# A change to a kernel

A Trainium2 kernel in raw Bass for eight cores. Each change is traced through the code before it is run; then its result is given, and at the end why.

## The reference

~~~python
import jax, jax.numpy as jnp
from jax import lax
import numpy as np
D_MODEL = 2048
BATCH = 2
SEQ = 8192
DEPTH = 2
N_MIXERS = 2
CONV_WIDTH = 3
CHUNK = 128
SG_GROUPS = 8
SG_WIDTH = D_MODEL
D_FF = 5632
RMS_EPS = 1e-5
N_A = (DEPTH + 1) // 2
N_B = DEPTH // 2
kernel_name = "hybrid_shortconv_spatialgate_convffn"
def rmsnorm(x, g):
    xf = x.astype(jnp.float32)
    inv = lax.rsqrt(jnp.mean(xf * xf, axis=-1, keepdims=True) + RMS_EPS)
    return (xf * inv).astype(x.dtype) * g
def causal_dwconv3(x, w):
    s = x.shape[1]
    xp = jnp.pad(x, ((0, 0), (CONV_WIDTH - 1, 0), (0, 0)))
    return xp[:, :s] * w[0] + xp[:, 1:s + 1] * w[1] + xp[:, 2:s + 2] * w[2]
def short_conv_mixer(h, w_in, w_conv, w_out):
    bcx = jnp.einsum('bsd,de->bse', h, w_in)
    gb, gc, xs = jnp.split(bcx, 3, axis=-1)
    y = gb * causal_dwconv3(gc * xs, w_conv)
    return jnp.einsum('bsd,de->bse', y, w_out)
def spatial_gating_mixer(h, w_in, v_norm, w_s, b_s, w_out):
    bsz, s, _ = h.shape
    z = jax.nn.gelu(jnp.einsum('bsd,de->bse', h, w_in))
    u, v = jnp.split(z, 2, axis=-1)
    v = rmsnorm(v, v_norm)
    n_chunks = s // CHUNK
    vr = v.reshape(bsz, n_chunks, CHUNK, SG_GROUPS, SG_WIDTH // SG_GROUPS)
    mask = jnp.tril(jnp.ones((CHUNK, CHUNK), dtype=w_s.dtype))
    ws = w_s * mask
    mixed = jnp.einsum('hts,bnshc->bnthc', ws, vr) + b_s.T[None, None, :, :, None]
    gate = mixed.reshape(bsz, s, SG_WIDTH)
    return jnp.einsum('bsd,de->bse', u * gate, w_out)
def conv_ffn(h, w_up, conv_w, conv_b, w_down):
    up = jnp.einsum('bsd,df->bsf', h, w_up)
    up = causal_dwconv3(up, conv_w) + conv_b
    g, a = jnp.split(up, 2, axis=-1)
    return jnp.einsum('bsf,fd->bsd', jax.nn.silu(g) * a, w_down)
def setup_inputs(seed: int = 0) -> dict:
    key = jax.random.key(seed)
    ks = jax.random.split(key, 20)
    f32 = jnp.float32
    D = D_MODEL
    def nrm(k, shape, scale):
        return jax.random.normal(k, shape, f32) * scale
    def gain(k, shape):
        return 1.0 + 0.02 * jax.random.normal(k, shape, f32)
    return {
        "x": nrm(ks[0], (BATCH, SEQ, D), 1.0),
        "a_norm": gain(ks[1], (N_A, D)),
        "a_in": nrm(ks[2], (N_A, D, 3 * D), D ** -0.5),
        "a_conv": nrm(ks[3], (N_A, CONV_WIDTH, D), CONV_WIDTH ** -0.5),
        "a_out": nrm(ks[4], (N_A, D, D), D ** -0.5),
        "b_norm": gain(ks[5], (N_B, D)),
        "b_in": nrm(ks[6], (N_B, D, 2 * SG_WIDTH), D ** -0.5),
        "b_vnorm": gain(ks[7], (N_B, SG_WIDTH)),
        "b_ws": nrm(ks[8], (N_B, SG_GROUPS, CHUNK, CHUNK), CHUNK ** -0.5),
        "b_bs": gain(ks[9], (N_B, SG_GROUPS, CHUNK)),
        "b_out": nrm(ks[10], (N_B, SG_WIDTH, D), SG_WIDTH ** -0.5),
        "f_norm": gain(ks[11], (DEPTH, D)),
        "f_up": nrm(ks[12], (DEPTH, D, 2 * D_FF), D ** -0.5),
        "f_conv_w": nrm(ks[13], (DEPTH, CONV_WIDTH, 2 * D_FF), CONV_WIDTH ** -0.5),
        "f_conv_b": nrm(ks[14], (DEPTH, 2 * D_FF), 0.01),
        "f_down": nrm(ks[15], (DEPTH, D_FF, D), D_FF ** -0.5),
        "final_norm": gain(ks[16], (D,)),
    }
def reference(x, a_norm, a_in, a_conv, a_out, b_norm, b_in, b_vnorm, b_ws, b_bs, b_out,
              f_norm, f_up, f_conv_w, f_conv_b, f_down, final_norm):
    for i in range(DEPTH):
        j = i // N_MIXERS
        if i % N_MIXERS == 0:
            h = rmsnorm(x, a_norm[j])
            x = x + short_conv_mixer(h, a_in[j], a_conv[j], a_out[j])
        else:
            h = rmsnorm(x, b_norm[j])
            x = x + spatial_gating_mixer(h, b_in[j], b_vnorm[j], b_ws[j], b_bs[j], b_out[j])
        h = rmsnorm(x, f_norm[i])
        x = x + conv_ffn(h, f_up[i], f_conv_w[i], f_conv_b[i], f_down[i])
    return rmsnorm(x, final_norm)
~~~

## The kernel

This version passes the check below. Parts that the changes do not touch are left out, as marked.

~~~python
from collections import deque
from contextlib import ExitStack
import numpy as np
import concourse.bass as bass
import concourse.mybir as mybir
from concourse.bass_utils import run_bass_kernel_spmd
F32 = mybir.dt.float32
BF16 = mybir.dt.bfloat16
AF = mybir.ActivationFunctionType
ALU = mybir.AluOpType
D = 2048
DFF = 5632
NCH = 16
NFC = 44
NQ = 22
# ... lines 16 to 23 left out
N = 344
NN = 342
# ... lines 26 to 29 left out
G_A, G_F0, G_B, G_F1, G_FIN, VN = 0, 16, 32, 48, 64, 80
# ... lines 31 to 35 left out
class Sched:
# ... lines 37 to 44 left out
    def need(self, eng, tok):
# ... lines 46 to 48 left out
        if self.waited[eng].get(sem, 0) >= val:
            return
        self.waited[eng][sem] = val
        self.streams[eng].append(("wait", sem, val))
    def op(self, eng, fn, reads=(), writes=(), dma=False):
        best = {}
        for k in reads:
            t = self.last_w.get(k)
            if t is not None and best.get(t[0], (0, 0))[1] < t[1]:
                best[t[0]] = t
        for k in writes:
            t = self.last_w.get(k)
            if t is not None and best.get(t[0], (0, 0))[1] < t[1]:
                best[t[0]] = t
            for t in self.readers.get(k, {}).values():
                if best.get(t[0], (0, 0))[1] < t[1]:
                    best[t[0]] = t
        if dma:
            i = self.dma_next[eng]
            self.dma_next[eng] = i + 1 if i + 1 < NSP[eng][1] else NSP[eng][0]
            if self.dma_val[i]:
                t = (f"d{i}", self.dma_val[i], "dma")
                if best.get(t[0], (0, 0))[1] < t[1]:
                    best[t[0]] = t
        for t in best.values():
            self.need(eng, t)
        if not dma:
            self.cnt[eng] += 1
            tok = ("e_" + eng, self.cnt[eng], eng)
            inc = 1
        else:
            self.dma_val[i] += 16
            tok = (f"d{i}", self.dma_val[i], "dma")
            inc = 16
        self.streams[eng].append(("op", fn, tok[0], inc))
        for k in writes:
            self.last_w[k] = tok
            self.readers[k] = {}
        for k in reads:
            self.readers.setdefault(k, {})[tok[0]] = tok
        return tok
class Mem:
    def __init__(self, nc, S):
        self.nc, self.S, self.live, self.n = nc, S, [], 0
    def new(self, name, off, cols, dt, gran):
        return Buf(self, name, off, cols, dt, gran)
class Buf:
    def __init__(self, M, name, off, cols, dt, gran):
# ... lines 97 to 103 left out
        S = M.S
# ... lines 105 to 129 left out
        M.live = keep + [self]
    def __getitem__(self, ix):
        return self.t[ix]
    def k(self, c0, c1):
        return [(self.id, i) for i in range(c0 // self.gran, (c1 - 1) // self.gran + 1)]
def build_program():
    nc = bass.Bass("TRN2", target_bir_lowering=False)
    S = Sched()
    M = Mem(nc, S)
    es = ExitStack()
    def dram(name, shape, kind="ExternalInput", dt=F32):
        return nc.dram_tensor(name, shape, dt, kind=kind).ap()
    xh = dram("xh", [128, NCH, L])
    xa = dram("xa", [128, NCH * L])
    cst_d = dram("cst", [128, NCST])
    bsb_d = dram("bsb", [128, 1024])
    wst_d = dram("wst", [128, 1024])
    wmask_d = dram("wmask", [128, 1024])
    a_in_d = dram("a_in", [16, 128, 6144])
    a_out_d = dram("a_out", [8, 128, 4096])
    f_up_d = dram("f_up", [2 * NQ * 2, 128, 4096])
    f_dn_d = dram("f_dn", [2 * NCH, 128, 5632])
    b_u_d = dram("b_u", [8, 128, 4096])
    b_v_d = dram("b_v", [8, 128, 4096])
    b_o_d = dram("b_o", [8, 128, 4096])
    out_d = dram("out", [128, NCH, TOK], kind="ExternalOutput")
# ... lines 156 to 161 stand in the diff
    ps = es.enter_context(nc.psum_tensor("ps", [128, 4096], F32))
    rr = {"bank": 0}
    def nbank():
        b = rr["bank"]
        rr["bank"] = (b + 1) % 8
        return b
    def pk(b):
# ... lines 169 to 174 left out
    R = M.new("R", 3936, 2056, F32, 2)
    A0 = 12160
    ones16 = M.new("onesb", A0 + 129344, 128, BF16, 128)
    S.op("sp", lambda e: e.dma_start(out=cst[:, :], in_=cst_d), writes=cst.k(0, NCST), dma=True)
    S.op("dve", lambda e: e.memset(ones32[:, :], 1.0), writes=ones32.k(0, 128))
    S.op("dve", lambda e: e.memset(ones16[:, :], 1.0), writes=ones16.k(0, 128))
    S.op("dve", lambda e: e.memset(epsb[:, :], EPS), writes=epsb.k(0, 1))
    CK = cst.k(0, 1)
    def cc(col):
        return cst[:, col:col + 1]
    def mm(bank, n, pairs, reads, start=True, stop=True, col0=0):
# ... lines 186 to 193 left out
    def load(buf, c0, c1, src, reads=(), eng="sp", view=None):
        o = buf[:, c0:c1] if view is None else view
        S.op(eng, lambda e: e.dma_start(out=o, in_=src), reads=list(reads), writes=buf.k(c0, c1), dma=True)
    def store(dst, buf, c0, c1, writes, view=None, eng="sp"):
        i = buf[:, c0:c1] if view is None else view
        S.op(eng, lambda e: e.dma_start(out=dst, in_=i), reads=buf.k(c0, c1), writes=list(writes), dma=True)
    def cast(dst, src, key):
        S.op("pool", lambda e: e.dma_start(out=dst, in_=src), writes=[key], dma=True)
    def act(out, in_, func, reads, writes, **kw):
        S.op("act", lambda e: e.activation(out=out, in_=in_, func=func, **kw), reads=reads, writes=writes)
    def tt(eng, out, a, b, op, reads, writes):
        S.op(eng, lambda e: e.tensor_tensor(out=out, in0=a, in1=b, op=op), reads=reads, writes=writes)
    def stt(out, a, scalar, b, op0, op1, reads, writes):
        S.op("dve", lambda e: e.scalar_tensor_tensor(out=out, in0=a, scalar=scalar, in1=b, op0=op0, op1=op1),
             reads=reads, writes=writes)
    def rstd_of(bank, n, t0):
        act(R[:, t0:t0 + n], bk(bank, 0, n), AF.Sqrt, [pk(bank)] + epsb.k(0, 1), R.k(t0, t0 + n),
            scale=1.0 / D, bias=epsb[:, 0:1])
        S.op("dve", lambda e: e.reciprocal(out=R[:, t0:t0 + n], in_=R[:, t0:t0 + n]),
             reads=R.k(t0, t0 + n), writes=R.k(t0, t0 + n))
# ... lines 214 to 257 left out
    def a_xload(w, eng="sp"):
        t0, t1 = AX[w]
# ... lines 260 to 267 left out
        load(s, 0, 6144, a_in_d[j], eng="pool")
# ... lines 269 to 271 left out
    def a_norm(w):
        t0, t1 = AX[w]
# ... lines 274 to 280 left out
        def sqb(g):
# ... lines 282 to 284 left out
            for c in range(4 * g, 4 * g + 4):
                r = st[c]
                S.op("pe", lambda e, r=r, c=c: e.matmul(bk(b, 0, n), ones16[:, :], r[:, 0:n], start=(c == 0), stop=(c == NCH - 1)),
                     reads=r.k(0, n) + ones16.k(0, 128), writes=[pk(b)])
# ... lines 289 to 301 left out
    bg = deque()
    def ahead(loads, works, depth):
        def first():
            for f in loads[:depth]:
                f()
# ... lines 307 to 311 left out
    def pump(n):
        while n > 0 and bg:
            bg.popleft()()
            n -= 1
    ytile = {}
    def a_unit(j, w, each=None, fine=False):
        t0, n = AWIN[w]
        n2 = n + 2
        c0 = t0 - 2
        p, wi = w // 2, w % 2
        if (p, j) not in ytile:
            ytile[p, j] = M.new("y", Y0 + p * YT + j * YS, 2 * n, BF16, n)
        bks = [nbank() for _ in range(3)]
        bgb, bgc, bxs = bks
        s = wload[j]
        hr = [k for c in range(NCH) for k in hAk(c, c0, c0 + n2)]
        if fine:
            for kk in range(NCH):
                for part, b in enumerate(bks):
                    S.op("pe", lambda e, part=part, b=b, kk=kk: e.matmul(
                        bk(b, 0, n2), s[:, (part * 16 + kk) * 128:(part * 16 + kk + 1) * 128], hA[:, kk * L + c0:kk * L + c0 + n2],
                        start=(kk == 0), stop=(kk == NCH - 1)), reads=s.k(0, 1) + hAk(kk, c0, c0 + n2), writes=[pk(b)])
        else:
            for part in (2, 1, 0):
                b = bks[part]
# ... lines 337 to 343 stand in the diff
        tt("dve", t2[:, 0:n2], bk(bgc, 0, n2), t1[:, 0:n2], ALU.mult, [pk(bgc)] + tk[0], tk[1])
        act(t3[:, 0:n], t2[:, 2:n2], AF.Identity, tk[1] + CK, tk[2], scale=cc(AC + j * 3 + 2))
        for tap in (1, 0):
            stt(t3[:, 0:n], t2[:, tap:tap + n], cc(AC + j * 3 + tap), t3[:, 0:n], ALU.mult, ALU.add, tk[1] + tk[2] + CK, tk[2])
        yb = ytile[p, j]
        o = wi * n
        tt("dve", yb[:, o:o + n], bk(bgb, 2, n2), t3[:, 0:n], ALU.mult, [pk(bgb)] + tk[2], yb.k(o, o + n))
# ... lines 351 to 359 left out
    a_unit(0, 0, fine=True)
# ... lines 361 to 363 left out
    a_unit(1, 0)
    for f in sqs[2:] + hs:
        f()
    todo = deque()
    def each(k):
        for _ in range(k):
            if todo:
                todo.popleft()()
    for w in range(1, 6):
        a_xload(w + 2) if w + 2 < 6 else None
        if w + 1 < 6:
# ... lines 375 to 381 stand in the diff
    PZ = A0 + 77056
    wo = []
    def wo_place(i):
        wo.append(M.new("wo", PZ + (2 - i) * 8192, 4096, BF16, 4096))
        load(wo[i], 0, 4096, wo_d[i], reads=[("wo", i)], eng="act")
    for j in range(3, NCH):
        if j == NCH - 1:
            wo_place(0)
            wo_place(1)
        for w in range(6):
            a_unit(j, w)
        if j + 3 < NCH:
# ... lines 394 to 403 stand in the diff
        def blk(b, kk):
            return hp[:, (b * 8 + kk) * N:(b * 8 + kk + 1) * N]
        def bkey(b, kk):
            return hp.k((b * 8 + kk) * N, (b * 8 + kk + 1) * N)
        hv = hp[:, 0:56 * N].rearrange("p (b k n) -> p b k n", k=8, n=N)
        got = {}
        def fetch(kk):
            for c in (kk, kk + 8):
# ... lines 412 to 436 stand in the diff
        a, b = tiles[T]
        n = b - a
        cs = [2 * cp + ci for cp in cps for ci in range(2)]
        pend = {}
        rr["bank"] = (rr["bank"] + 1) // 2 * 2 % 8
        same = wins[0][1] == wins[1][1]
        xd = len(xb) - 2
        def xload(c):
            q = ring("xb", xb)
            load(q, 0, n, xs_d[si][:, c, a:b], reads=xkeys(si, c, a, b))
            pend[c] = q
        for i in range(xd):
            xload(cs[i])
        for i, c in enumerate(cs):
            if i % 2 == 0:
                s, done = get_w(c // 2)
            if i + xd < NCH:
                xload(cs[i + xd])
# ... lines 455 to 457 left out
            for (w0, wn, rd, rk) in wins:
                bb = nbank()
                bbs.append(bb)
                mm(bb, wn, [(s[:, (ci * 16 + kk) * 128:(ci * 16 + kk + 1) * 128], rd(kk)) for kk in range(NCH)],
                   s.k(0, 1) + [k for kk in range(NCH) for k in rk(kk)])
            if i == 0:
                while late:
                    late.pop(0)()
            if same:
# ... lines 467 to 469 left out
                tt("dve", xv, xv, ps[:, bb * 512:bb * 512 + 1024].rearrange("p (b c) -> p b c", c=512)[:, :, 0:wn], ALU.add,
                   xc.k(0, n) + [pk(bb), pk(bb + 1)], xc.k(0, n))
            for (w0, wn, rd, rk), bb in [] if same else zip(wins, bbs):
                o = w0 - a
                tt("dve", xc[:, o:o + wn], xc[:, o:o + wn], bk(bb, 0, wn), ALU.add, xc.k(0, n) + [pk(bb)], xc.k(0, n))
            stat_add(i == 0, xc[:, 0:n], xc.k(0, n), n, sq, acc)
            store(xs_d[si + 1][:, c, a:b], xc, 0, n, [("x", si + 1, T, c)], eng="act")
            if i % 2 == 1:
                done()
# ... lines 479 to 501 stand in the diff
    fup = {}
    def fup_h(p):
        fup["h", p] = M.new("h", A0 + p * 38528, 56 * N, BF16, N)
# ... lines 505 to 513 stand in the diff
        o = ZT + 16512
        fup["S"] = {}
        for i, nm in enumerate(("s1", "s4", "s5", "c21", "c12", "X")):
            fup["S"][nm] = M.new(nm, o + i * 1376, N, F32, N)
        fup["mo"] = [M.new("mo", o + 8256 + i * 2752, 4 * NN, BF16, 2 * NN) for i in range(2)]
    def wcomb(slot, stg, w):
        def b(i):
            return slot[:, i * w:(i + 1) * w]
        def kk(i):
            return slot.k(i * w, (i + 1) * w)
        b12, k12 = stg[:, 0:w], stg.k(0, w)
        b21, k21 = stg[:, w:2 * w], stg.k(w, 2 * w)
        todo = []
        for o, u, uk, v, vk, op in ((4, b21, k21, b(0), kk(0), ALU.subtract), (2, b(0), kk(0), b(1), kk(1), ALU.add), (6, b21, k21, b(1), kk(1), ALU.add),
# ... lines 528 to 538 stand in the diff
        def __init__(self, l, n, q, ty, p):
            self.l, self.n, self.q, self.ty, self.p = l, n, q, ty, p
            self.slot, self.hp = fup["wA"][(2 * q + ty) % 2], fup["h", p]
            b0 = 4 * (n % 2)
            self.bA, self.bB, self.bC, self.bD = b0, b0 + 1, b0 + 2, b0 + 3
            i = q % 11
            self.j = 22 * (q // 11) + i
            if ty == 0:
                self.T = fup["Tg"][2 * p:2 * p + 2]
            else:
                k = fmul["s"] = (fmul["s"] + 1) % 2
                self.T = fup["Ta"][2 * k:2 * k + 2]
        def prod(self, bank, wb, hb, start):
            slot, hp = self.slot, self.hp
            mm(bank, N, [(slot[:, wb * 1024 + kk * 128:wb * 1024 + (kk + 1) * 128], hp[:, (hb * 8 + kk) * N:(hb * 8 + kk + 1) * N]) for kk in range(8)],
               slot.k(wb * 1024, wb * 1024 + 1024) + hp.k(hb * 8 * N, (hb + 1) * 8 * N), start, True)
        def copy(self, nm, bank):
            q = fup["S"][nm]
            act(q[:, :], bk(bank, 0, N), AF.Copy, [pk(bank)], q.k(0, N))
        def comb(self, o, a, b, op):
            o, a, b = [fup["S"][i] for i in (o, a, b)]
            tt("pool", o[:, :], a[:, :], b[:, :], op, a.k(0, N) + b.k(0, N), o.k(0, N))
# ... lines 561 to 563 left out
        def view(self, jj):
            bb = self.bA if jj == 0 else self.bC
            T = self.T[jj]
            return (T, T[:, 0:684].rearrange("p (b c) -> p b c", c=NN), self.j + 11 * jj + NFC * self.ty,
                    ps[:, bb * 512:bb * 512 + 1024].rearrange("p (b c) -> p b c", c=512), [pk(bb), pk(bb + 1)])
        def tap(self, jj):
            T, Tv, ch, v, k = self.view(jj)
            act(Tv, v[:, :, 2:N], AF.Identity, k + CK, T.k(0, 1), scale=cc(FW[self.l] + ch * 3 + 2), bias=cc(FB[self.l] + ch))
        def taps(self, jj):
            T, Tv, ch, v, k = self.view(jj)
            for t in (1, 0):
                stt(Tv, v[:, :, t:t + NN], cc(FW[self.l] + ch * 3 + t), Tv, ALU.mult, ALU.add, k + T.k(0, 1) + CK, T.k(0, 1))
        def silu(self, jj):
            if self.ty == 0:
                T = self.T[jj]
                act(T[:, 0:684], T[:, 0:684], AF.Silu, T.k(0, 1), T.k(0, 1))
    def up_mult(s):
        mo = fup["mo"][fmul["n"] % 2]
        fmul["n"] += 1
        for jj in range(2):
            Tg, Ta = fup["Tg"][2 * s.p + jj], s.T[jj]
            tt("pool", mo[:, jj * 684:(jj + 1) * 684], Tg[:, 0:684], Ta[:, 0:684], ALU.mult, Tg.k(0, 1) + Ta.k(0, 684), mo.k(jj * 684, (jj + 1) * 684))
        for jj in range(2):
            j = s.j + 11 * jj
            store(mq_d[s.p][:, j, :], mo, jj * 684, (jj + 1) * 684, [("m", s.p, j)])
    def f_up(l, hook, casts):
# ... lines 590 to 596 stand in the diff
                sets += [(q, ty, p) for ty in range(2) for p in range(3)]
        left = {}
        for (q, ty, p) in sets:
            left[2 * q + ty] = left.get(2 * q + ty, 0) + 1
        loaded = 2
        todo = deque()
        prev = prev2 = None
        for idx, (q, ty, p) in enumerate(sets):
            u = 2 * q + ty
            s = Set(l, idx, q, ty, p)
            s.prod(s.bB, 4, 3, True)
            s.copy("s4", s.bB)
            if prev:
                prev.into(prev.bD, "X")
            s.prod(s.bA, 2, 4, True)
            if prev:
                prev.tap(1)
            s.copy("s1", s.bA)
# ... lines 615 to 620 stand in the diff
            while late:
                rr["bank"] = 6
                late.pop(0)()
            s.copy("s5", s.bC)
            s.comb("s4", "s4", "s5", ALU.subtract)
# ... lines 626 to 631 stand in the diff
            if prev:
                prev.silu(1)
# ... lines 634 to 649 stand in the diff
                loaded += 1
            if left[u] == 0 and casts:
                cast(*casts.pop(0))
            hook(len(sets) - 1 - idx)
        prev.into(prev.bD, "X")
        prev.tap(1)
        prev.taps(0)
        prev.silu(0)
        if prev2.ty == 1:
# ... lines 659 to 663 left out
    MROW = 2 * NN
    MB = 60192
    WDN = A0 + 120384
    def m_piece(p, h):
        off = A0 + MB * (p % 2) + (38304 if h else 0)
# ... lines 669 to 702 left out
    def f_down(l, si, after, last_x=None):
        xbs = [M.new("xb", A0 + 154176 + i * 2752, 684, F32, 684) for i in range(3)]
        sq = M.new("sq", A0 + 162432, 684, F32, 684)
# ... lines 706 to 718 left out
        for n in range(NS):
# ... lines 720 to 722 left out
            for h in range(2):
                if n == 0 and h == 0:
                    for cut in ((0, 28), (28, 42), (42, 44)):
                        js = order[cut[0]:cut[1]]
                        rk = []
                        for j in js:
                            mb = fdn["m", p, 1 if j >= 28 else 0]
                            rk += mb.k((j - (28 if j >= 28 else 0)) * MROW, (j - (28 if j >= 28 else 0)) * MROW + 1)
                        def fn(e, js=js, w=w, b=b, rows=[m_row(0, j, 0, NN) for j in js]):
                            ins = None
                            for j, r in zip(js, rows):
                                ins = e.matmul(bk(b, 0, NN), w[:, j * 128:(j + 1) * 128], r, start=(j == 0), stop=(j == 43))
                            return ins
                        S.op("pe", fn, reads=rk + w.k(0, 1), writes=[pk(b)])
                else:
                    mm(b + h, NN, [(w[:, j * 128:(j + 1) * 128], m_row(p, j, h * NN, (h + 1) * NN)) for j in range(NFC)], w.k(0, 1) + m_keys(p))
            if n + 1 < NS:
                xload(n + 1)
            while late:
                rr["bank"] = 2 * ((n + 2) % 4)
                late.pop(0)()
            acc = accs[p % 2]
            X = xbuf[n]
            xk = X.k(0, 684)
            xv = X[:, 0:684].rearrange("p (b c) -> p b c", c=NN)
            tt("dve", xv, xv, ps[:, b * 512:b * 512 + 1024].rearrange("p (b c) -> p b c", c=512)[:, :, 0:NN], ALU.add,
               xk + [pk(b), pk(b + 1)], xk)
# ... lines 750 to 755 stand in the diff
            if c == NCH - 1:
                late.append(lambda acc=acc, p=p: (stat_fin(acc, 684, FS[p]), after(p, -1)))
                if p == 2 and last_x is not None:
                    rr["bank"] = 2 * ((n + 2) % 4)
                    late.pop(0)()
            if p < 2 and c == 3:
                for h in range(2):
                    m_piece(p + 1, h)
                    rows = (0, 7, 14, 21, 28) if h == 0 else (28, 36, 44)
                    for r0, r1 in zip(rows, rows[1:]):
# ... lines 766 to 809 stand in the diff
        n = (b - a) // 2
        wins = [(a + wi * n, n, (lambda kk, wi=wi, n=n, T=T: ytile[T, kk][:, wi * n:wi * n + n]),
                 (lambda kk, wi=wi, n=n, T=T: ytile[T, kk].k(wi * n, wi * n + n))) for wi in range(2)]
        proj(T, AT, seq[8 * T:8 * T + 8], wo_get, 0, xb, sq, accs[T % 2], wins, a_after)
    pump(1000)
    bst = {}
    def b_h(T, place, xlb, si=2):
        t0, t1 = BT[T]
        n = t1 - t0
        hb = M.new("hB", place, NCH * 768, BF16, 768)
        bst["h", T] = hb
        got = {}
        def fetch(c):
            b = got[c] = ring("bxl", xlb)
            load(b, 0, n, xs_d[si][:, c, t0:t1], reads=xkeys(si, c, t0, t1))
        def f(c):
            b = got[c]
            for (u0, u1) in ((0, 384), (384, n)):
                stt(hb[:, c * 768 + u0:c * 768 + u1], b[:, u0:u1], cc(G_B + c), R[:, t0 + u0:t0 + u1], ALU.mult, ALU.mult,
                    b.k(0, n) + R.k(t0 + u0, t0 + u1) + CK, hb.k(c * 768, c * 768 + 768))
            if T == 2:
                S.op("dve", lambda e: e.memset(hb[:, c * 768 + n:c * 768 + 768], 0.0), writes=hb.k(c * 768, c * 768 + 768))
        return ahead([lambda c=c: fetch(c) for c in range(NCH)], [lambda c=c: f(c) for c in range(NCH)], len(xlb))
    def b_first():
        wb = [M.new("wb", A0 + 87680 + i * 8192, 4096, BF16, 4096) for i in range(3)]
        order = []
        for T in range(3):
            order += list(range(24))
        st = {"n": 0}
        def wnext():
# ... lines 840 to 844 left out
            load(s, 0, 4096, wb_d[order[i]], reads=[("wb", order[i])], eng="act")
# ... lines 846 to 848 left out
    def mixer_b():
        wb, wnext, nxt = bst["w"]
        def take():
            return nxt.pop(0)
        def more():
            s = wnext()
            if s is not None:
                nxt.append(s)
        wsr = [M.new("wsr", ZW + i * 2048, 1024, BF16, 1024) for i in range(6)]
        wsTm = M.new("wsTm", ZW + 12288, 1024, F32, 1024)
        bsb = M.new("bsb", ZW + 16384, 1024, F32, 1024)
        tmps = [M.new("tmp", ZW + 20480 + i * 2048, 512, F32, 512) for i in range(6)]
        accs = [M.new("acc", A0 + 112256, 768, F32, 768)]
        def o_get(cp):
# ... lines 863 to 869 stand in the diff
        vb = M.new("v", A0 + 63104, 6 * 2048, BF16, 256)
        sm = M.new("ss", A0 + 115328, 64, F32, 8)
        rv = M.new("rv", A0 + 132480, 8, F32, 8)
        load(wsTm, 0, 1024, wst_d)
        load(bsb, 0, 1024, bsb_d)
        for hf in range(2):
            load(tmps[hf], 0, 512, wmask_d[:, hf * 512:(hf + 1) * 512])
        for hf in range(2):
            tt("dve", wsTm[:, hf * 512:(hf + 1) * 512], wsTm[:, hf * 512:(hf + 1) * 512], tmps[hf][:, :], ALU.mult,
               wsTm.k(0, 1) + tmps[hf].k(0, 1), wsTm.k(0, 1))
        for T in range(3):
            t0, t1 = BT[T]
            nt = t1 - t0
            hb = bst["h", T]
            nfull = nt // 128
            tail = nt % 128
            nchunk = nfull + (1 if tail else 0)
# ... lines 887 to 898 stand in the diff
                fup_x()
                bg.extend(h_build(fup_h(0), 0, 3, G_F1, fup["xl"], True))
            bst["ug"] = ug
            hk = [k for c in range(NCH) for k in hb.k(c * 768, c * 768 + 768)]
            for q in range(8):
                s = take()
                for ci in range(nchunk):
                    b = nbank()
                    mm(b, 256, [(hb[:, kk * 768 + ci * 128:kk * 768 + ci * 128 + 128], s[:, kk * 256:(kk + 1) * 256]) for kk in range(NCH)],
                       s.k(0, 1) + hk)
                    while late:
                        late.pop(0)()
                    t = ring("btmp", tmps)
                    act(t[:, 0:256], bk(b, 0, 256), AF.Gelu_apprx_tanh, [pk(b)], t.k(0, 1))
                    S.op("act", lambda e, t=t, ci=ci, q=q: e.activation(out=t[:, 256:512], in_=t[:, 0:256], func=AF.Square,
                                                                        accum_out=sm[:, ci * 8 + q:ci * 8 + q + 1]),
                         reads=t.k(0, 1), writes=t.k(0, 1) + sm.k(ci * 8, ci * 8 + 8))
                    o = ci * 2048 + q * 256
                    S.op("dve", lambda e, o=o, t=t: e.tensor_copy(out=vb[:, o:o + 256], in_=t[:, 0:256]), reads=t.k(0, 1), writes=vb.k(o, o + 256))
                more()
                pump(1)
            sv = sm[:, 0:8 * nchunk].rearrange("p (c q) -> p c q", q=8)
            S.op("dve", lambda e, sv=sv, nchunk=nchunk: e.tensor_reduce(out=rv[:, 0:nchunk], in_=sv, axis=mybir.AxisListType.X, op=ALU.add),
                 reads=sm.k(0, 8 * nchunk), writes=rv.k(0, 1))
            act(rv[:, 0:nchunk], rv[:, 0:nchunk], AF.Sqrt, rv.k(0, 1) + epsb.k(0, 1), rv.k(0, 1), scale=1.0 / D, bias=epsb[:, 0:1])
            S.op("dve", lambda e, nchunk=nchunk: e.reciprocal(out=rv[:, 0:nchunk], in_=rv[:, 0:nchunk]), reads=rv.k(0, 1), writes=rv.k(0, 1))
            for ci in range(nchunk):
                S.op("dve", lambda e, ci=ci: e.tensor_scalar(out=wsr[ci][:, :], in0=wsTm[:, :], scalar1=rv[:, ci:ci + 1], scalar2=None, op0=ALU.mult),
                     reads=rv.k(0, 1) + wsTm.k(0, 1), writes=wsr[ci].k(0, 1))
            def gates(it):
# ... lines 929 to 948 left out
                if wt:
                    stt(t2[:, nf:nf + wt], bk(b, nf, nf + wt), cc(VN + j), bsb[:, jg * 128:jg * 128 + wt], ALU.mult, ALU.add,
                        [pk(b)] + CK + bsb.k(0, 1), t2.k(0, 1))
                o = j * UW + c0
                tt("dve", ug[:, o:o + n], t1[:, 0:n], t2[:, 0:n], ALU.mult, t1.k(0, 1) + t2.k(0, 1), ug.k(o, o + n))
            gl = deque()
            for jg in range(8):
                s = take()
                for ji in range(2):
                    j = 2 * jg + ji
                    for wi, cis in enumerate(bw):
# ... lines 960 to 964 left out
                        mm(bu, n, [(s[:, (ji * 16 + kk) * 128:(ji * 16 + kk + 1) * 128], hb[:, kk * 768 + c0:kk * 768 + c0 + n]) for kk in range(NCH)],
                           s.k(0, 1) + hk)
                        gl.append((j, jg, wi, cis, nf, wt, n, c0, bu))
                        if len(gl) > (2 if jg == 0 else 1):
                            gates(gl.popleft())
                more()
                pump(1)
            while gl:
# ... lines 973 to 985 stand in the diff
                c0 = 128 * cis[0]
                wins.append((t0 + c0, n, (lambda kk, c0=c0, n=n, ug=ug, UW=UW: ug[:, kk * UW + c0:kk * UW + c0 + n]),
                             (lambda kk, c0=c0, n=n, ug=ug, UW=UW: ug.k(kk * UW + c0, kk * UW + c0 + n))))
            proj(T, BT, range(8), o_get, 2, xb, sq, accs[T % 2], wins, b_after)
        pump(1000)
    for l in range(2):
# ... lines 992 to 998 stand in the diff
        casts = [(wdn_d[l * NCH + c], f_dn_d[l * NCH + c], ("dn", l, c)) for c in range(NCH)]
        if l == 0:
            casts += [(wb_d[8 * i + q], d[q], ("wb", 8 * i + q)) for i, d in enumerate((b_v_d, b_u_d, b_o_d)) for q in range(8)]
        f_up(l, hook, casts)
        assert not casts
        if l == 0:
            def after(p, c):
                if p == 1 and c == -1:
                    bg.extend(b_h(0, A0 + 175968, [M.new("xl", A0 + 167936 + i * 3072, 768, F32, 768) for i in range(2)]))
                if p == 2 and c == 8:
                    b_first()
                pump(1)
            f_down(0, 1, after)
            pump(1000)
            mixer_b()
        else:
            fxl = [M.new("xl", A0 + 175968 + i * 2752, 688, F32, 688) for i in range(6)]
            def fin_ops(T):
                s = FS[T]
                def f(c):
                    def g():
                        b = ring("fxl", fxl)
                        load(b, 0, 684, xs_d[4][:, c, s:s + 684], reads=xkeys(4, c, s, s + 684))
                        stt(b[:, 0:684], b[:, 0:684], cc(G_FIN + c), R[:, s:s + 684], ALU.mult, ALU.mult,
                            b.k(0, 684) + R.k(s, s + 684) + CK, b.k(0, 684))
                        store(out_d[:, c, s - 4:s + 680], b, 0, 684, [("out", T, c)])
                    return g
                return [f(c) for c in range(NCH)]
            lastx = {}
            def last_x(c):
                lastx[c] = M.new("xz", A0 + MB + c * 2752, 684, F32, 684)
                return lastx[c]
            def after(p, c):
                if c == -1 and p < 2:
                    bg.extend(fin_ops(p))
                pump(1)
            f_down(1, 3, after, last_x)
# ... lines 1036 to 1045 stand in the diff
        def make(engname):
            def body(e):
                for item in S.streams[engname]:
                    if item[0] == "wait":
                        e.wait_ge(sems[item[1]], item[2])
                    else:
                        ins = item[1](e)
                        ins.then_inc(sems[item[2]], item[3])
                if engname == "sp":
                    for i in range(NDS):
                        if S.dma_val[i]:
                            e.wait_ge(sems[f"d{i}"], S.dma_val[i])
# ... lines 1058 to 1137 left out
        t0 = 0 if qi == 0 else 2
# ... lines 1139 to 1141 left out
~~~

## The check

Each version is built for the chip and then run in the instruction-level simulator with its race detector on. The run must end, and the outputs must be finite and agree with the reference within bounds. A version can fail by a data race, a semaphore race, a deadlock, NaN or inf, wrong values, a read of memory that it has not written, or a refusal by the build. The simulator fills memory that was never written with NaN and refuses most reads of bytes that still belong to an earlier tile.

## Change 1, to the kernel above

~~~diff
--- before.py
+++ after.py
@@ -156,6 +156,7 @@
     xs_d = [xh] + [dram(f"xs{i}", [128, NCH, L], kind="Internal") for i in range(1, 5)]
     wo_d = dram("wo16", [8, 128, 4096], kind="Internal", dt=BF16)
     wdn_d = dram("wdn16", [2 * NCH, 128, 5632], kind="Internal", dt=BF16)
+    wu_d = dram("wu16", [4, 128, 4096], kind="Internal", dt=BF16)
     wb_d = dram("wb16", [24, 128, 4096], kind="Internal", dt=BF16)
     mq_d = [dram(f"mq{p}", [128, NFC, 2 * NN], kind="Internal", dt=BF16) for p in range(3)]
     sems = {n: es.enter_context(nc.semaphore(n)) for n in ["e_" + e for e in ENGS] + [f"d{i}" for i in range(NDS)]}
@@ -337,7 +338,7 @@
                 mm(b, n2, [(s[:, (part * 16 + kk) * 128:(part * 16 + kk + 1) * 128], hA[:, kk * L + c0:kk * L + c0 + n2]) for kk in range(NCH)],
                    s.k(0, 1) + hr)
                 if each:
-                    each(2 if part == 2 else 1)
+                    each(2 if part else 1)
         t1, t2, t3 = [ring("tmp", tmps) for _ in range(3)]
         tk = [t.k(0, 1) for t in (t1, t2, t3)]
         act(t1[:, 0:n2], bk(bxs, 0, n2), AF.Copy, [pk(bxs)], tk[0])
@@ -375,7 +376,9 @@
             sqs, hs = a_norm(w + 1)
             todo.extend(sqs + hs)
         for j, v in ([(0, 1), (1, 1), (2, 0), (2, 1)] if w == 1 else [(j, w) for j in range(3)]):
-            a_unit(j, v, each)
+            a_unit(j, v, each, fine=(j, v) == (0, 1))
+            if (j, v) == (0, 1):
+                each(4)
             if w == 5:
                 load_wa(j + 3)
         each(99)
@@ -394,10 +397,12 @@
             load_wa(j + 3)
         if j < 11:
             cast(wo_d[j - 3], a_out_d[j - 3], ("wo", j - 3))
+        elif j < 15:
+            cast(wu_d[j - 11], f_up_d[(j - 11) // 2 * 2 * NQ + (j - 11) % 2], ("wu", j - 11))
     def pairs(buf, o):
         t = buf[:, o:o + N]
         return bass.AP(tensor=t.tensor, offset=t.offset, ap=[list(t.ap[0]), [NN, 2], [1, N]])
-    def h_build(hp, p, si, gcol, xlb, zero, engs="ddddd"):
+    def h_build(hp, p, si, gcol, xlb, zero, engs="ddddd", fine=False):
         s = FS[p]
         t0, t1 = s - 2, s + 2 * NN
         n = t1 - t0
@@ -412,25 +417,42 @@
                 b = got[c] = ring("xl", xlb)
                 z0 = 2 if zero else 0
                 load(b, z0, n, xs_d[si][:, c, t0 + z0:t1], reads=xkeys(si, c, t0 + z0, t1))
+        def mul(kk, c, w0):
+            b = got[c]
+            if zero:
+                for w in range(2):
+                    o, ok = blk(w0 + w, kk), bkey(w0 + w, kk)
+                    z = 2 if w == 0 else 0
+                    stt(o[:, z:N], b[:, w * NN + z:w * NN + N], cc(gcol + c), R[:, t0 + w * NN + z:t0 + w * NN + N], ALU.mult, ALU.mult,
+                        b.k(0, n) + R.k(t0 + w * NN + z, t0 + w * NN + N) + CK, ok)
+                    if z:
+                        S.op("dve", lambda e, o=o: e.memset(o[:, 0:2], 0.0), writes=ok)
+            else:
+                stt(hv[:, w0:w0 + 2, kk, :], pairs(b, 0), cc(gcol + c), pairs(R, t0), ALU.mult, ALU.mult,
+                    b.k(0, n) + R.k(t0, t0 + NN + N) + CK, bkey(w0, kk) + bkey(w0 + 1, kk))
+        def sums(kk):
+            for i, (o, u, v, op) in enumerate(((4, 0, 3, ALU.add), (6, 0, 2, ALU.add), (5, 1, 3, ALU.add),
+                                               (2, 2, 3, ALU.subtract), (1, 1, 0, ALU.subtract))):
+                tt({"d": "dve", "p": "pool"}[engs[i]], blk(o, kk), blk(u, kk), blk(v, kk), op, bkey(u, kk) + bkey(v, kk), bkey(o, kk))
         def step(kk):
             def f():
-                for c, w0 in ((kk, 0), (kk + 8, 2)):
-                    b = got[c]
-                    if zero:
-                        for w in range(2):
-                            o, ok = blk(w0 + w, kk), bkey(w0 + w, kk)
-                            z = 2 if w == 0 else 0
-                            stt(o[:, z:N], b[:, w * NN + z:w * NN + N], cc(gcol + c), R[:, t0 + w * NN + z:t0 + w * NN + N], ALU.mult, ALU.mult,
-                                b.k(0, n) + R.k(t0 + w * NN + z, t0 + w * NN + N) + CK, ok)
-                            if z:
-                                S.op("dve", lambda e, o=o: e.memset(o[:, 0:2], 0.0), writes=ok)
-                    else:
-                        stt(hv[:, w0:w0 + 2, kk, :], pairs(b, 0), cc(gcol + c), pairs(R, t0), ALU.mult, ALU.mult,
-                            b.k(0, n) + R.k(t0, t0 + NN + N) + CK, bkey(w0, kk) + bkey(w0 + 1, kk))
-                for i, (o, u, v, op) in enumerate(((4, 0, 3, ALU.add), (6, 0, 2, ALU.add), (5, 1, 3, ALU.add),
-                                                   (2, 2, 3, ALU.subtract), (1, 1, 0, ALU.subtract))):
-                    tt({"d": "dve", "p": "pool"}[engs[i]], blk(o, kk), blk(u, kk), blk(v, kk), op, bkey(u, kk) + bkey(v, kk), bkey(o, kk))
+                mul(kk, kk, 0)
+                mul(kk, kk + 8, 2)
+                sums(kk)
             return f
+        if fine:
+            works = []
+            for kk in range(8):
+                works += [lambda kk=kk: mul(kk, kk, 0), lambda kk=kk: mul(kk, kk + 8, 2), lambda kk=kk: sums(kk)]
+            d = len(xlb) // 2
+            def first():
+                for kk in range(d):
+                    fetch(kk)
+            def more(i):
+                works[i]()
+                if i % 3 == 1 and i // 3 + d < 8:
+                    fetch(i // 3 + d)
+            return [first] + [lambda i=i: more(i) for i in range(24)]
         return ahead([lambda kk=kk: fetch(kk) for kk in range(8)], [step(kk) for kk in range(8)], len(xlb) // 2)
     late = []
     def proj(T, tiles, cps, get_w, si, xb, sq, acc, wins, after_c):
@@ -479,23 +501,6 @@
             if i == NCH - 1:
                 late.append(lambda: (stat_fin(acc, n, a), after_c(T, -1)))
             after_c(T, i)
-    def ring_plan(seq, nslots):
-        held = [None] * nslots
-        used = [-1] * nslots
-        slot, issue = [], {}
-        for i, x in enumerate(seq):
-            if x in held:
-                q = held.index(x)
-            else:
-                def far(q):
-                    nx = [k for k in range(i, len(seq)) if seq[k] == held[q]]
-                    return (nx[0] if nx else len(seq), -used[q])
-                q = max(range(nslots), key=far)
-                issue.setdefault(used[q], []).append((x, q))
-                held[q] = x
-            used[q] = i
-            slot.append(q)
-        return slot, issue
     ZF = A0 + 115584
     ZW = A0 + 134880
     ZT = A0 + 167648
@@ -505,9 +510,11 @@
         return fup["h", p]
     def fup_x():
         fup["xl"] = [M.new("xl", ZF + o, 688, F32, 688) for o in (0, 2752, 5504, 8256)]
-    def fup_w():
-        fup["wA"] = [M.new("wA", ZW + i * 14336, 7168, BF16, 1024) for i in range(2)]
-        fup["wB"] = M.new("wB", ZW + 28672, 2048, BF16, 1024)
+    fup["wA"] = [None, None]
+    def fup_w(i):
+        fup["wA"][i] = M.new("wA", ZW + i * 14336, 7168, BF16, 1024)
+        if i == 1:
+            fup["wB"] = M.new("wB", ZW + 28672, 2048, BF16, 1024)
     def fup_t():
         fup["Ta"] = [M.new("Ta", ZF + 11008 + i * 2752, 684, F32, 684) for i in range(3)] + [M.new("Ta", ZT + 30272, 684, F32, 684)]
         fup["Tg"] = [M.new("Tg", ZT + i * 2752, 688, F32, 688) for i in range(6)]
@@ -528,11 +535,15 @@
                                     (5, b12, k12, b(1), kk(1), ALU.subtract), (3, b(0), kk(0), b12, k12, ALU.add)):
             todo.append(lambda eng="dve", o=o, u=u, uk=uk, v=v, vk=vk, op=op: tt(eng, b(o), u, v, op, uk + vk, kk(o)))
         return todo
-    def up_load(l, u):
-        slot, stg = fup["wA"][u % 2], fup["wB"]
-        src = f_up_d[l * 2 * NQ + u]
-        load(slot, 0, 2048, src[:, 0:2048], eng="pool")
-        load(stg, 0, 2048, src[:, 2048:4096], eng="pool")
+    def up_load(l, u, stg=None):
+        slot = fup["wA"][u % 2]
+        stg = stg or fup["wB"]
+        if u < 2:
+            src, eng, rk = wu_d[2 * l + u], "sp", [("wu", 2 * l + u)]
+        else:
+            src, eng, rk = f_up_d[l * 2 * NQ + u], "pool", []
+        load(slot, 0, 2048, src[:, 0:2048], reads=rk, eng=eng)
+        load(stg, 0, 2048, src[:, 2048:4096], reads=rk, eng=eng)
         return wcomb(slot, stg, 1024)
     fmul = {"n": 0, "s": 0}
     class Set:
@@ -590,7 +601,7 @@
         sets = []
         for q in range(NQ):
             if q == 0:
-                sets += [(q, ty, p) for p in range(3) for ty in range(2)]
+                sets += [(q, ty, p) for ps_ in ((0, 1), (2,)) for ty in range(2) for p in ps_]
             elif q == NQ - 1:
                 sets += [(q, 0, 0), (q, 0, 1), (q, 1, 0), (q, 1, 1), (q, 0, 2), (q, 1, 2)]
             else:
@@ -615,6 +626,7 @@
             if prev:
                 prev.taps(0)
                 prev.silu(0)
+            pump(1)
             if prev2 and prev2.ty == 1:
                 up_mult(prev2)
             s.prod(s.bC, 1, 6, True)
@@ -626,6 +638,7 @@
             s.comb("X", "s1", "s4", ALU.add)
             if prev:
                 prev.taps(1)
+            pump(1)
             s.prod(s.bB, 0, 5, False)
             s.copy("c21", s.bB)
             s.comb("X", "X", "c21", ALU.subtract)
@@ -634,16 +647,19 @@
             full = idx + 1 < len(sets) and 2 * sets[idx + 1][0] + sets[idx + 1][1] == loaded - 1
             for _ in range(len(todo) if full else min(2, len(todo))):
                 todo.popleft()()
+            pump(1)
             s.prod(s.bA, 6, 2, False)
             s.into(s.bA, "s4")
+            pump(1)
             s.prod(s.bC, 5, 0, False)
             s.copy("c12", s.bC)
             s.comb("X", "X", "c12", ALU.add)
             s.tap(0)
+            pump(1)
             s.prod(s.bD, 3, 1, True)
             prev2, prev = prev, s
             left[u] -= 1
-            pump(2)
+            pump(1)
             if left[u] == 0 and loaded < 2 * NQ:
                 assert not todo
                 todo.extend([lambda: None] * 2 + up_load(l, loaded))
@@ -750,6 +766,8 @@
             if n + 3 < NS:
                 dn_load(l, n + 3)
             stat_add(c == 0, X[:, 0:684], xk, 684, sq, acc)
+            if last_x is not None and p == 2 and c < 6:
+                act(X[:, 0:684], X[:, 0:684], AF.Copy, xk + CK, xk, scale=cc(G_FIN + c))
             if not (last_x is not None and p == 2):
                 o = FST[p] - FS[p]
                 store(xs_d[si + 1][:, c, FST[p]:FS[p] + 684], X, 0, 684, [("x", si + 1, p, c)], view=X[:, o:684])
@@ -766,44 +784,36 @@
                         m_load(p + 1, h, r0, r1)
             after(p, c)
     wo_place(2)
+    for i in range(4):
+        wo.append(M.new("wo", A0 + 38528 + i * 8192, 4096, BF16, 4096))
     xb = [M.new("xb", PZ + 24576 + i * 2752, 688, F32, 688) for i in range(4)]
     accs = [M.new("acc", o, 688, F32, 688) for o in (PZ + 24576 + 11008, A0 + 197856)]
-    sqA = M.new("sq", A0 + 38528, 688, F32, 688)
+    sqA = M.new("sq", A0 + 71296, 688, F32, 688)
     seq = [cp if T != 1 else 7 - cp for T in range(3) for cp in range(8)]
-    wslot, wissue = ring_plan(seq, 3)
+    wslot = [0, 1, 2, 3, 4, 5, 6, 0] + [0, 6, 5, 4, 3, 2, 1, 0] + [0, 1, 2, 0, 1, 2, 0, 1]
+    wissue = {0: (3, 3), 1: (4, 4), 2: (5, 5), 3: (6, 6), 4: (7, 0), 8: (0, 0), 16: (3, 0), 17: (4, 1), 18: (5, 2), 19: (6, 0), 20: (7, 1)}
     wpos = {"i": 0}
     def wo_issue(i):
-        for cp, q in wissue.get(i, ()):
+        if i in wissue:
+            cp, q = wissue[i]
             load(wo[q], 0, 4096, wo_d[cp], reads=[("wo", cp)], eng="act")
     def wo_get(cp):
         i = wpos["i"]
         wpos["i"] += 1
         assert seq[i] == cp
         return wo[wslot[i]], lambda: wo_issue(i)
-    assert wissue[-1] == [(0, 0), (1, 1), (2, 2)]
     fup_x()
+    def units(l, u, stg=None):
+        cs = []
+        return [lambda: cs.extend(up_load(l, u, stg))] + [lambda: cs.pop(0)()] * 5
     def a_after(T, i):
         if i == -1 and T < 2:
-            steps = h_build(fup_h(T), T, 1, G_F0, fup["xl"], False)
-            if T == 1:
-                fup_w()
-                steps = with_units(0, steps)
-            bg.extend(steps)
-        if i == -1 or i % 2 == 1:
+            s = h_build(fup_h(T), T, 1, G_F0, fup["xl"], False, "ddddd" if T == 0 else "dddpp")
+            fup_w(T)
+            w = units(0, T, M.new("wB", A0 + 129600, 2048, BF16, 1024) if T == 0 else None)
+            bg.extend([s[0], w[0], s[1], s[2], s[3], w[1], s[4], w[2], s[5], w[3], s[6], w[4], s[7], w[5], s[8]])
+        if i >= 0:
             pump(1)
-        if T == 2 and i % 4 != 1:
-            pump(1)
-    def with_units(l, steps):
-        cs = [[], []]
-        def issue(u):
-            cs[u].extend(up_load(l, u))
-        todo = [steps[0], lambda: issue(0)]
-        for i, f in enumerate(steps[1:]):
-            todo.append(f)
-            todo += [lambda: cs[0].pop(0)()] if i < 5 else [lambda: cs[1].pop(0)()]
-            if i == 4:
-                todo.append(lambda: issue(1))
-        return todo + [lambda: cs[1].pop(0)()] * 2
     for T in range(3):
         a, b = AT[T]
         sq = sqA if T < 2 else M.new("sq", ZT, 688, F32, 688)
@@ -863,7 +873,7 @@
             return take(), more
         def b_after(T, i):
             pump(1)
-            if T == 2 and i % 4 != 1:
+            if T == 2 and i % 3 == 2:
                 pump(1)
         xl2 = [M.new("xl", ZF + i * 3072, 768, F32, 768) for i in range(3)]
         sq = M.new("sq", ZF + 13792, 768, F32, 768)
@@ -887,12 +897,14 @@
             bw = [list(range(0, 3)), list(range(3, nfull))]
             if T == 0:
                 UW = 772
-                ug = M.new("ug", A0, NCH * UW, BF16, 4)
-                bg.extend(b_h(1, A0 + 24704, xl2))
+                ug = M.new("ug", A0 + 38400, NCH * UW, BF16, 4)
+                bg.extend(b_h(1, A0 + 13824, xl2))
             elif T == 1:
                 UW = 644
                 ug = M.new("ug", ZT, NCH * UW, BF16, 4)
                 accs.append(M.new("acc", ZT + 20608, 640, F32, 640))
+                bg.extend(b_h(2, A0 + 38528, xl2))
+                pump(1)
             else:
                 ug = bst["ug"]
                 pump(1000)
@@ -973,13 +985,14 @@
                 gates(gl.popleft())
             if T == 0:
                 xb = [M.new("xb", A0 + 190848 + i * 3072, 768, F32, 768) for i in range(3)]
-            if T == 1:
-                bg.extend(b_h(2, A0 + 38528, xl2))
-                pump(1)
             if T == 2:
                 pump(1000)
-                fup_w()
-                bg.extend(with_units(1, h_build(fup_h(1), 1, 3, G_F1, fup["xl"], False)))
+                fup_w(0)
+                fup_w(1)
+                s = h_build(fup_h(1), 1, 3, G_F1, fup["xl"], False, "dddpp")
+                w, v = units(1, 0), units(1, 1)
+                bg.extend([s[0], w[0], s[1], s[2]] + w[1:3] + [s[3]] + w[3:5] + [s[4], w[5], v[0]] + s[5:] + v[1:])
+                pump(2)
             wins = []
             for wi, cis in enumerate(bw):
                 n = 128 * len(cis) + (tail if wi == 1 else 0)
@@ -992,7 +1005,7 @@
         si = 1 if l == 0 else 3
         gcol = G_F0 if l == 0 else G_F1
         fup_t()
-        bg.extend(h_build(fup_h(2), 2, si, gcol, fup["xl"] + fup["Tg"][4:6], False, "dppdp"))
+        bg.extend(h_build(fup_h(2), 2, si, gcol, fup["xl"] + fup["Tg"][4:6], False, "dddpp", True))
         pump(1)
         def hook(left, l=l):
             f_tail(l, left)
@@ -1036,10 +1049,13 @@
             pump(1000)
             s = FS[2]
             o = FST[2] - s
-            for c in range(NCH):
+            for c in (6, 0, 7, 8, 1, 9, 10, 2, 11, 12, 3, 13, 4, 14, 5, 15):
                 X = lastx[c]
-                stt(X[:, 0:684], X[:, 0:684], cc(G_FIN + c), R[:, s:s + 684], ALU.mult, ALU.mult,
-                    X.k(0, 684) + R.k(s, s + 684) + CK, X.k(0, 684))
+                if c < 6:
+                    tt("pool", X[:, 0:684], X[:, 0:684], R[:, s:s + 684], ALU.mult, X.k(0, 684) + R.k(s, s + 684), X.k(0, 684))
+                else:
+                    stt(X[:, 0:684], X[:, 0:684], cc(G_FIN + c), R[:, s:s + 684], ALU.mult, ALU.mult,
+                        X.k(0, 684) + R.k(s, s + 684) + CK, X.k(0, 684))
                 store(out_d[:, c, FST[2] - 4:TOK], X, 0, 684, [("out", 2, c)], view=X[:, o:684])
     eng_attr = {"pe": "tensor", "act": "scalar", "dve": "vector", "pool": "gpsimd", "sp": "sync"}
     with nc.Block() as block:
~~~

### Trace

1. The hunks, in order.
 - `wu_d`: a DRAM bf16 scratch of 4 pieces.
 - `each(2 if part else 1)`: pops 2, 2, 1 per unit.
 - `a_unit(0, 1)` becomes fine and is followed by `each(4)`.
 - Casts for j = 11..14 write `("wu", 0..3)`.
 - `h_build` is split into `mul` and `sums`, with a `fine` list of 25 items.
 - `ring_plan` and `with_units` go.
 - `fup_w(i)` places one slot at a time; `up_load` gains `stg` and an sp path for u < 2.
 - The q = 0 order of sets changes.
 - `f_up` gets five new `pump(1)` calls and its final `pump(2)` becomes `pump(1)`.
 - `f_down` scales X for c < 6 on act.
 - There are seven `wo` slots, a hand table, a moved `sqA`, and a temporary `wB` at A0+129600.
 - Mixer B moves `ug` to A0+38400 and h(1) to A0+13824, and starts h(2) earlier.
 - `h_build(fup_h(2), ..., "dddpp", True)`.
 - The final multiply is shared between pool and dve.

2. Casts. For j = 11, 12, 13, 14 the source index `(j - 11) // 2 * 2 * NQ + (j - 11) % 2` is 0, 1, 44, 45, and the destinations are 0..3. `up_load` reads `wu_d[2 * l + u]` under key `("wu", 2 * l + u)`, standing for `f_up_d[44 * l + u]`. Both match. The casting DMA goes out from pool, which the Trainium skill requires for a cast; the sp load is bf16 to bf16. Its wait on the cast comes from `last_w`.

3. The `wo` table, by position. T0 uses slots 0..6, then 0: pieces 3, 4, 5, 6 are issued after positions 0..3 into slots 3..6, and piece 7 after position 4 into slot 0, last used at position 0. T1 wants 7, 6, ..., 0 and takes 0, 6, 5, 4, 3, 2, 1, 0; piece 0 is issued into slot 0 after position 8 and read at 15. T2 takes 0, 1, 2 and then 3, 4, 5, 6, 7 in slots 0, 1, 2, 0, 1, issued after positions 16..20. Every read finds its piece.

4. Space. Slots 3..6 cover A0+38528..71296 and `sqA` 71296..74048. `fup_h(1)` takes 38528..77056 only in `a_after(1, -1)`, which runs from `late` inside T = 2, where slots 0..2 and a `sq` at ZT serve. `wA[0]` is A0+134880..149216, placed after T = 0. `Y0` is not printed, so this overlap with y tiles cannot be decided from the lines. The temporary `wB`, 129600..133696, begins exactly where `ones16` ends (129344 + 256). T = 0's 15 items get 16 pumps during T = 1.

5. Mixer B. h(1) is 13824 + 24576 = 38400 and `ug` is 38400 + 24704 = 63104, where `vb` begins. h(2) at 38528..63104 covers T = 0's `ug` only once `proj` for T = 0 has been emitted. h(1) has had 32 pumps for 17 items before T = 1. h(2) gets 1 + 16 pumps by the end of the U part, and T = 2 begins with `pump(1000)` before `fup_x()`. For T = 2 the list has 21 items; 16 + 5 pumps in `b_after` plus `pump(2)` drain it. `w[5]` precedes `v[0]`, so the shared `wB` is consumed before it is refilled.

6. Set order for q = 0: (ty0,p0), (ty0,p1), (ty1,p0), (ty1,p1), (ty0,p2), (ty1,p2). u = 0 runs out at idx 4 and u = 2 is loaded; at idx 5 `full` holds since the next u is 2 and `loaded - 1` is 2. u = 1 runs out at idx 5. `todo` is empty at each assert. p = 2 is first multiplied at idx 4. The h(2) list has 25 items; 1 pump before the loop plus 6 for each of idx 0..3 makes 25. Just enough.

7. Does every one of those 25 items find its inputs ready? `mul` for p = 2 reads `pairs(R, t0)` with t0 = FS[2] - 2. R for the new residual is written by `stat_fin(acc, n, a)`, and for T = 2 of `proj` that is only appended: `late.append(lambda: (stat_fin(acc, n, a), after_c(T, -1)))`. After the projection come `pump(1000)`, `fup_t()`, `bg.extend(...)` and `pump(1)`, none of which drains `late`. The drain is `while late: rr["bank"] = 6` in `f_up`.

8. Idx 0 by hand. `bg` was emptied by `pump(1000)`. The pump before the loop runs `first`, which only loads. In the loop come `prod(bB)`, `copy`, `prod(bA)`, `copy`, then the new `pump(1)` ahead of `s.prod(s.bC, 1, 6, True)`. That pops `more(0)`, which calls `mul(0, 0, 0)`. Only afterwards does `while late` run `stat_fin` for tile 2. The second new pump, after `taps(1)`, lies past the drain. The removed arrangement had its only in-loop pump, `pump(2)`, at the end of the trip, after the drain.

9. Does tracking repair this? `op` reads `last_w` as it stands at emission. At `mul(0, 0, 0)` the last writer of R's tile-2 keys is an older norm. The later `stat_fin` waits for this reader and then overwrites. The order is definite, so there is no race and no hang, but the value is stale. On l = 0 R holds phase A's value, the rstd of the input x, if `a_norm` calls `rstd_of`; its body is partly left out. On l = 1 it is the rstd from `f_down` of layer 0, over the columns that mixer tile 2 should have refreshed.

10. Size. `mul(0, 0, 0)` builds channel block 0 for both windows of p = 2: 128 of 2048 channels for a third of the tokens. For l = 0, x has variance near 1 and x plus mixer near 2, so the factor is about 1.0 instead of 0.71. That is 41 % on a sixteenth of h, about 10 % of h's norm, and it enters every up-projection of those tokens. `sums(0)` spreads the same block into the combined blocks. The numbers stay finite. Layer 1 repeats it more weakly. The check's bound is not printed.

11. Remaining places. `act(X, X, AF.Copy, scale=cc(G_FIN + c))` comes after `stat_add` has read X, with keys for X and the constants, so the statistics are of the unscaled X. ScalarE takes a per-partition scale. The pool `tt` has SBUF operands only, which GpSimd may read. The final order lists 0..15 once each. The fine `a_unit(0, 1)` opens three groups in three different banks, and `each(4)` follows the groups, so no start flag clears another group's bits.

12. Weighing. The slot table, the addresses and the pump totals close. The one fault found is certain on every schedule: a multiply emitted before the statistic it needs. It gives finite wrong h values in both layers, so a value mismatch is the forecast. The doubt is whether the bound is wide enough to hide an error of a few per cent on a third of the tokens.

Verdict before the run: it gives wrong values (chance of passing: 14 in 100).

### Result

The version gave wrong values.

~~~text
output 0 (2, 8192, 2048): relative error 4.166e-02 (under 2e-2 is asked for); farthest at (0, 1655, 225): 1.3535597324371338 for 0.9452213048934937
~~~

## Trying a fix

Steps 7 to 9 found it: the loop's first `pump(1)` emits `mul(0, 0, 0)` before `late` runs `stat_fin`. Row 1655 likely lies in p = 2's windows; the down projection spreads the stale block over all channels, 225 included, hence 4.166e-02. The pump belongs after the drain.

~~~diff
--- before.py
+++ after.py
@@ -627,5 +627,4 @@
                 prev.taps(0)
                 prev.silu(0)
-            pump(1)
             if prev2 and prev2.ty == 1:
                 up_mult(prev2)
@@ -634,4 +633,5 @@
                 rr["bank"] = 6
                 late.pop(0)()
+            pump(1)
             s.copy("s5", s.bC)
             s.comb("s4", "s4", "s5", ALU.subtract)
~~~

Every multiply for p = 2 is now emitted after `stat_fin` has written R. Each trip still pumps six times, so the 25 items still end with idx 3, before p = 2 is first multiplied and before `Tg[4:6]` are needed for taps. The drain keeps its place and bank 6. The old accumulator lies under block 6 of h(2), written only by later `sums`. What remains is a second value error hidden under the first. Chance of passing: 88 in 100.

The patched version passed the check.

The pass confirms that the early pop alone kept this version from the bound; the patched version was not run on a chip. It cures the fault in both layers and keeps all six pumps of a trip; the one that stood ahead of `s.prod(s.bC, 1, 6, True)` now follows that product and the drain.

## Why change 1 failed

The deciding rule comes from the code: `op` ties a reader to the writer known when the reader is emitted, so a writer still in `late` does not count. A chip would be harmed too, since the semaphores enforce the stale order. Before the change, the loop's only pump, `pump(2)`, followed the drain, and the pumps inside the deferred `after_c(T, -1)` ran only after `stat_fin`.

The trace in hindsight. Steps 7 and 8 decided it: nothing drains `late` before the loop, and one new pump precedes `while late`. Step 6's total is exact for layer 0 only: on layer 1 the drain also calls `b_after(2, -1)`, which pops two more items after `stat_fin`, since `-1 % 3` is 2, so the list empties two pumps sooner, still within idx 3. Recounts agree otherwise: 25 items against 1 + 6 × 4 pumps, 21 items against 16 + 5 + 2, 15 items against 16, and the seven-slot table. The result settles the doubt in steps 10 and 12 about the bound. Step 9 leaned on the partly left-out `a_norm`, step 10's size on an estimated variance, and step 4 left the overlap with the y tiles open; the patched version keeps that placement and passes.

To carry over. When a change adds points that drain a background queue, find the first item each can pop and check that any deferred writer of its inputs, here `stat_fin` in `late`, is emitted earlier; tracking by emission order turns a late writer into a stale read without any race. When a pop is then moved or suppressed, recount that the queue still empties before its first consumer.
